# A change to a kernel

A Trainium2 kernel in raw Bass. Each change is traced through the code before it is run; then its result is given, and at the end why.

## The inputs

From the reference program:

~~~python
D_MODEL = 2048
BATCH = 1
SEQ = 256
DEPTH = 1
CHUNK = 64
D_MIX = D_MODEL
D_A = D_MIX // 2
D_B = D_MIX - D_A
GROUP_DIM = 64
N_GROUPS_A = D_A // GROUP_DIM
N_GROUPS_B = D_B // GROUP_DIM
CONV_A_WIDTH = 3
CONV_B_WIDTH = 31
D_IN = 3 * D_A + 2 * D_B
D_FF = 4 * D_MODEL
EPS = 1e-6
HEAD_DIM = 128
H_A = 4
H_B = 6
H_C = 6
N_HEADS = H_A + H_B + H_C
H_SOFT = H_B + H_C
MIX_WIDTH = N_HEADS * HEAD_DIM
N_BRANCH = 3
D_FF_2 = -(-(8 * D_MODEL) // (3 * 256)) * 256
Q_BLOCK = 128
MOBA_BLOCK = 256
MOBA_TOPK = 3
MOBA_Q_CHUNK = 32
DILATIONS = ((128, 1), (512, 4), (2048, 16))
BAND_BLOCK = 128
N_BUCKETS = 32
MAX_DISTANCE = 2048
RMS_EPS = 1e-6
NEG_INF = -1e30
_drawn_inputs = setup_inputs
def setup_inputs(seed=0):
    out = dict(first_inputs(seed))
    for name, value in second_inputs(seed + 1).items():
        if name != "x":
            out[name + "_2"] = value
    return out
def setup_inputs(seed=0):
    import zlib
    import numpy as np
    out = dict(_drawn_inputs(seed))
    spreads = {}
    factors = {'ln_b_gain': 5.358,
     'ln_b_bias': 6.458,
     'mix_post_gain': 3.519,
     'mlp_pre_gain': 4.043,
     'mlp_post_gain': 4.452,
     'g_mix_2': 8.0,
     'q_gain_2': 8.0,
     'k_gain_2': 8.0,
     'g_ffn_2': 6.31}
    for name, (base, spread) in spreads.items():
        noise = np.random.default_rng([zlib.crc32(name.encode()), seed]).standard_normal(out[name].shape)
        drawn = base * np.exp(spread * noise) if base else spread * noise
        out[name] = __import__('jax').numpy.asarray(drawn.astype(out[name].dtype))
    for name, factor in factors.items():
        out[name] = (out[name] * factor).astype(out[name].dtype)
    return out
~~~

## The kernel

This version passes the check below. Parts that the changes do not touch are left out, as marked.

~~~python
from contextlib import ExitStack
import concourse.bass as bass
import numpy as np
from concourse import mybir
F32 = mybir.dt.float32
F32R = mybir.dt.float32r
U16 = mybir.dt.uint16
ACT = mybir.ActivationFunctionType
ALU = mybir.AluOpType
AX = mybir.AxisListType
P = 128
D = 2048
S = 256
TT = S // P
W = 512
NCH = D // W
RING = 4
KS = 2
KT = D // P
SPU = KT // KS
EPS = 1e-6
D_A = D // 2
K_A, K_B = 3, 31
# ... lines 24 to 28 left out
SUM_RING, ADD_RING = 4, 3
FF1 = 4 * D
FF2 = 5632
NH = 16
# ... lines 33 to 36 left out
G_MIXPRE, G_MLPPRE, G_MIX2, G_FFN2 = 0, 16, 32, 48
G_CBIAS, G_LNG, G_LNB, G_CONVA = 64, 72, 80, 88
# ... lines 39 to 41 left out
U_IN, U_OUT, U_MLP, U_QK, U_V, U_G0, U_B0, U_J, U_OUT2, U_FF = 0, 10, 14, 46, 54, 58, 61, 64, 82, 86
G_IN, G_OUT, G_MLP, G_QK, G_V, G_G0, G_B0, G_J, G_OUT2, G_FF = 0, 80, 112, 368, 432, 464, 488, 496, 592, 624
# ... lines 44 to 53 stand in the diff
def build_program(nc, t):
    ctx = ExitStack()
    with ctx:
        base = -(-nc.sbuf_base // 32) * 32
        ctx.enter_context(nc.sbuf_tensor("arena", [P, 207 * 256], F32))
        def at(name, kb, shape, dt=F32):
            return nc.alloc_sbuf_tensor_at(name, shape, dt, offset=base + int(kb * 1024))
# ... lines 61 to 67 left out
        a_hi = at("a_hi", 48, [P, KT, S], F32R)
        a_lo = at("a_lo", 64, [P, KT, S], F32R)
        b_hi = at("b_hi", 80, [P, KT, S], F32R)
        b_lo = at("b_lo", 96, [P, KT, S], F32R)
# ... lines 72 to 86 left out
        dg = at("dg", 170, [P, TT, P])
        yb = at("yb", 153.5, [P, CT, S])
        tap_sum = [at("tap_sum0", 88, [P, 4, S]), at("tap_sum1", 92, [P, 4, S]),
# ... lines 90 to 98 stand in the diff
        gain = at("gain", 176, [P, D])
        gate = at("gate", 176, [P, 3, TT, W])
        ev = at("ev", 188, [P, 2, TT, W])
        zz = at("zz", 196, [P, TT, W])
# ... lines 103 to 113 left out
        cols = at("cols", 201.5, [P, 3 * P])
# ... lines 115 to 120 left out
        qkg = at("qkg", 206.125, [P, 2 * NH])
# ... lines 122 to 131 left out
        tp = ps("tp", [P, 2, W])
# ... lines 133 to 139 left out
        evacuated = sem("evacuated")
        turned = sem("turned")
        split_hi = sem("split_hi")
        split_lo = sem("split_lo")
        took = sem("took")
        z_ready = sem("z_ready")
        planes_ready = sem("planes_ready")
        planes_turned = sem("planes_turned")
        join_done = sem("join_done")
# ... lines 149 to 166 left out
        h_ready = sem("h_ready")
# ... lines 168 to 188 left out
        wide_zero = sem("wide_zero")
# ... lines 190 to 194 left out
        w_in2 = t["w_in_2"][0].rearrange("(k p) n -> p k n", p=P)
        w_br = t["w_branch_2"][0].rearrange("(k p) n -> p k n", p=P)
        w_out2 = t["w_out_2"][0].rearrange("(k p) n -> p k n", p=P)
# ... lines 198 to 235 left out
        def _(sp):
            def load(s, g, src):
                ring = s % RING
                if g is not None:
                    sp.wait_ge(lo_ready, g - RING + 1)
# ... lines 241 to 252 stand in the diff
                sp.dma_start(h[:, :, c], x_v[:, :, c]).then_inc(x_in[c], 16)
                load(c, None, w_in[:, ks(c), IN_COLS[0]:IN_COLS[0] + W])
# ... lines 255 to 257 left out
            for r0, name, n in small:
                src = t[name][0]
                src = (src.rearrange("(c p) -> c p", p=P) if len(src.shape) == 1
                       else src.rearrange("k (c p) -> (k c) p", p=P))
                sp.dma_start(rows[r0:r0 + n, 0, :], src).then_inc(rows_in, 16)
            taps = t["conv_b_w"][0].rearrange("k (c p) -> (k c) p", p=P)
            for i in range(2):
                sp.dma_start(rows[0:124, 1 + i, :], taps[124 * i:124 * (i + 1), :]).then_inc(rows_in, 16)
            sp.dma_start(rows[0:H_SOFT, 3, :], t["q_gain_2"][0]).then_inc(rows_in, 16)
            sp.dma_start(rows[H_SOFT:2 * H_SOFT, 3, :], t["k_gain_2"][0]).then_inc(rows_in, 16)
            sp.dma_start(onehot[:, :], t["onehot"]).then_inc(line_in, 16)
            sp.dma_start(lmask[:, :], t["lmask"]).then_inc(line_in, 16)
            sp.dma_start(relb[:, :], t["rel_bias_2"]).then_inc(line_in, 16)
# ... lines 271 to 275 left out
            with sp.Fori(0, NCH // 2) as j:
                src = w_out[:, :, bass.ds(sp.snap(j * (2 * W)), 2 * W)]
                for i in range(2 * SPU):
                    part, unit, s = i // SPU, i // RING % 2, i % RING
                    load(i, G_OUT + j * (2 * SPU) + i,
                         src[:, ks(part * RING + s), unit * W:(unit + 1) * W])
            for b in range(FF1 // D):
# ... lines 283 to 323 stand in the diff
                            src = w_gu[:, ks(s), c0:c0 + W]
                        else:
                            c0 = (v - 2 * NCH) * W
                            src = w_dn2[:, b * KT + KS * s:b * KT + KS * s + KS, c0:c0 + W]
# ... lines 328 to 334 stand in the diff
                    load(g, g, w_gu[:, ks(s), c0:c0 + W])
            for j in range(NCH):
                for s in range(6):
                    g = G_DN3 + 6 * j + s
                    load(g, g, w_dn2[:, 2 * KT + KS * s:2 * KT + KS * s + KS, j * W:(j + 1) * W])
            for j in range(NCH):
                sp.wait_ge(h_ready, 3 * NCH + j + 1)
                sp.dma_start(out_v[:, :, j], h[:, :, j]).then_inc(out_stored, 16)
            sp.wait_ge(out_stored, 16 * NCH)
        @block.tensor
        def _(pe):
            def slots(g0, u, s_from, s_to, hi, lo, split0=None, n=SPU, k0=0, ring0=0, pair=0):
                if s_from == 0 and not (isinstance(u, int) and u < 2):
                    pe.wait_ge(evacuated, u - 1)
                for s in range(s_from, s_to):
                    if split0 is not None:
                        pe.wait_ge(split_lo, split0 + s + 1)
                    pe.wait_ge(lo_ready, g0 + (s + 1))
                    ring = (ring0 + s) % RING
                    for k in range(KS):
                        kt = k0 + KS * s + k
                        for tk in range(TT):
                            out = acc[:, pair, tk, :]
                            xh, xl = (part[:, kt, tk * P:(tk + 1) * P] for part in (hi, lo))
                            wh, wl = w_hi[:, ring, k, :], w_lo[:, ring, k, :]
                            nc.tensor.matmul(out, xh, wl, start=s == 0 and k == 0, stop=False)
                            nc.tensor.matmul(out, xh, wh, start=False, stop=False)
                            mm = nc.tensor.matmul(out, xl, wh, start=False,
                                                  stop=s == n - 1 and k == KS - 1)
                    mm.then_inc(slot_used, 1)
            def turn(src, need, free=None, banks=turn_banks[0]):
                pe.wait_ge(*need)
                for g in range(2):
                    if free is not None:
                        pe.wait_ge(free[0], free[1] + g)
                    for k in range(2):
                        for tk in range(TT):
                            c = (2 * g + k) * P
                            tr = nc.tensor.transpose(
                                banks[g][:, (2 * k + tk) * P:(2 * k + tk + 1) * P],
                                src[:, tk, c:c + P], ident[:, :])
                    tr.then_inc(turned, 1)
            def turn_residual(g, u, need, split0):
                for c in range(NCH):
                    free = (split_lo, split0 + 2 * c - 3) if c > 1 else None
# ... lines 380 to 440 left out
            def mlp_block(b, chunks_too):
# ... lines 442 to 450 left out
                for j in range(NCH):
                    gj = g + (NCH + j) * SPU
                    split0 = sp_ if j == 0 else None
                    slots(gj, u + (NCH + j), 0, SPU, b_hi, b_lo, split0=split0, pair=j % 2)
            mlp_block(0, True)
            for b in range(1, FF1 // D):
                mlp_block(b, False)
            turn_residual(G_QK, U_QK, [(h_ready, NCH + c + 1) for c in range(NCH)], S_N2)
            pe.wait_ge(split_lo, S_N2 + SPU)
            for i in range(NCH):
                for p_ in range(2):
# ... lines 462 to 468 stand in the diff
                return qkT[:, NH + n, :]
            def attend(n):
                if n < NH:
                    if n == 0:
                        pe.wait_ge(took, K_QK + 16)
# ... lines 474 to 520 left out
            def branches(g, u, ring0, pair0):
                s0 = 0
                for b, n in enumerate(BR_SLOTS):
                    slots(g + s0, u + b, 0, n, b_hi, b_lo, n=n, k0=KS * s0, ring0=ring0 + s0,
                          pair=(pair0 + b) % 2)
                    s0 += n
            pe.wait_ge(split_lo, S_O + NH)
            branches(G_B0, U_B0, 0, U_B0 % 2)
# ... lines 529 to 556 stand in the diff
                    kw = dict(split0=split0, n=down_slots, pair=j % 2, ring0=j * down_slots)
                    slots(gd + j * down_slots, ud + j, 0, 2, b_hi, b_lo, **kw)
                    if j == 0 and b == 2:
                        turn(zz, (z_ready, z + pairs))
                    slots(gd + j * down_slots, ud + j, 2, down_slots, b_hi, b_lo, **kw)
# ... lines 562 to 565 left out
        def _(act):
            def ticks(g0, s_from, s_to, ring0=0):
                for s in range(s_from, s_to):
                    ring = (ring0 + s) % RING
                    if isinstance(g0, int):
                        act.wait_ge(landed[ring], 16 * ((g0 + s) // RING + 1))
                        if g0 + s >= RING:
                            act.wait_ge(slot_used, g0 + s - RING + 1)
                    else:
                        act.wait_ge(landed[ring], g0 * 4 + 16 * (s // RING + 1))
                        act.wait_ge(slot_used, g0 + (s - RING + 1))
                    nc.scalar.activation(w_hi[:, ring], raw[:, ring], ACT.Copy).then_inc(hi_ready, 1)
            def evacuate(pair, used, dst, n=None, func=ACT.Copy):
# ... lines 579 to 582 left out
                for tk in range(TT):
                    a_ = nc.scalar.activation(dst[:, tk], acc[:, pair, tk], func,
                                              scale=rs[:, n, tk:tk + 1])
                a_.then_inc(evacuated, 1)
            def split(turned0, dst, k0, gain0=None, banks=turn_banks[0]):
                for g in range(2):
                    act.wait_ge(turned, turned0 + (g + 1))
                    if gain0 is None:
                        nc.scalar.activation(dst[:, bass.ds(k0 + 2 * g, 2), :].rearrange(
                            "p k s -> p (k s)"), banks[g], ACT.Copy).then_inc(split_hi, 1)
                        continue
                    for k in range(2):
                        kt = k0 + 2 * g + k
                        a_ = nc.scalar.activation(dst[:, kt, :], banks[g][:, k * S:(k + 1) * S],
# ... lines 597 to 616 stand in the diff
                        act.wait_ge(squared, before + (tk - 1))
                    nc.scalar.activation(junk[:, tk], src[:, tk], ACT.Square,
                                         accum_out=ssq[:, n, tk, c:c + 1]).then_inc(squared, 1)
# ... lines 620 to 629 left out
            def scale_taps():
                for i, (half_, k) in enumerate(SCALED):
                    act.wait_ge(took, 2 * half_ + 2)
                    p_ = i // 2
                    if i % 2 == 0:
                        dst = tap_sum[p_ % SUM_RING]
                        if p_ >= SUM_RING:
                            act.wait_ge(pair_added, p_ - SUM_RING + 1)
                    else:
                        dst = tap_add[p_ % ADD_RING]
# ... lines 640 to 642 left out
                    for q in range(4):
                        c = 4 * half_ + q
                        a_ = nc.scalar.activation(dst[:, q, :], gT[:, c, k:k + S],
# ... lines 646 to 657 left out
            def take_product(i):
                dst, pad, c0 = (gT, K_B - 1, 4 * i) if i < 2 else (cvT, K_A - 1, 4 * (i - 2))
# ... lines 660 to 666 left out
            for u in range(10):
# ... lines 668 to 692 left out
                if u >= 8:
                    for g in range(2):
                        act.wait_ge(ya, 2 * (u - 8) + g + 1)
                        k0 = 4 * (u - 8) + 2 * g
# ... lines 697 to 699 left out
            for c in range(CT):
                if c % 4 == 0:
                    act.wait_ge(ln_dve, 6 + c // 4)
                nc.scalar.activation(yb[:, c, :], convb[:, c, :], ACT.Silu,
                                     scale=cols[:, G_LNG + c:G_LNG + c + 1],
# ... lines 705 to 711 left out
            for j in range(NCH):
# ... lines 713 to 722 left out
                act.wait_ge(evacuated, U_OUT + j + 1)
                squares(1, j, ev[:, j % 2], 8 + 2 * j)
            def residual(n, g, turned0, gain0, before):
# ... lines 726 to 730 left out
                for c in range(NCH):
                    squares(n, c, h[:, :, c], before + 2 * c)
            residual(2, G_MLP, T_N1, G_MLPPRE, 16)
            def mlp_block(b, last=False):
                g = G_MLP + b * (2 * NCH * SPU)
# ... lines 736 to 743 stand in the diff
                    first = isinstance(b, int) and b + j == 0
                    unit_ticks(j, RING if first else 0, SPU)
                    act.wait_ge(rs_ok, 3)
                    act.wait_ge(z_ready, b * NCH + (4 + j))
                    act.wait_ge(ev_read, b * NCH + 4)
                    evacuate(j % 2, g + (j + 1) * SPU, ev[:, j % 2], 2)
                for j in range(NCH):
                    unit_ticks(NCH + j, 0, SPU - (last and j == NCH - 1))
                    act.wait_ge(z_ready, b * NCH + 8)
# ... lines 753 to 761 left out
            with act.Fori(0, NCH) as i:
                for p_ in range(2):
                    g = G_QK + i * (2 * SPU) + p_ * SPU
                    ticks(g, SPU, SPU + RING)
                    act.wait_ge(rs_ok, 5)
# ... lines 767 to 779 stand in the diff
                    act.wait_ge(att_dve, att_dve_at["sum", n - 1])
                    nc.scalar.activation(x0[:, :], x0[:, :], ACT.Exp).then_inc(att_act, 1)
                elif H_STICK < n <= NH:
                    act.wait_ge(turned, T_ATT + n)
                    act.wait_ge(valued, n - 1)
                    nc.scalar.activation(pT[:, :], tp[:, (n - 1) % 2, 0:3 * P], ACT.Copy
                                         ).then_inc(took, 1)
                if n >= 2:
                    act.wait_ge(valued, n - 1)
                    nc.scalar.activation(b_hi[:, n - 2, :], po[:, 0:S], ACT.Copy).then_inc(split_hi, 1)
# ... lines 790 to 818 left out
            def merge(g, mstep0, z0, pair0):
                s0 = 0
                for b, n in enumerate(BR_SLOTS):
                    ticks(g, RING + s0, RING + s0 + n)
                    s0 += n
                    act.wait_ge(z_ready, z0)
                    if b == 2:
                        act.wait_ge(mstep, mstep0 + 1)
                    p_ = (pair0 + b) % 2
                    evacuate(p_, g + s0, ev[:, p_])
            for b in range(3):
                act.wait_ge(evacuated, U_B0)
                nc.scalar.activation(gate[:, b], gate[:, b], ACT.Sigmoid).then_inc(gated, 1)
            merge(G_B0, 0, 28, U_B0 % 2)
# ... lines 833 to 863 stand in the diff
                    act.wait_ge(rs_ok, 6)
                    if j % 2 == 0:
                        act.wait_ge(z_ready, z + j // 2)
# ... lines 867 to 872 left out
                for j in range(NCH):
# ... lines 874 to 881 left out
                    act.wait_ge(z_ready, z + pairs)
                    if j > 1:
                        if last:
                            act.wait_ge(h_ready, 3 * NCH + j - 1)
# ... lines 886 to 892 stand in the diff
        def _(dve):
            def tick(g0, s, ring0=0):
                ring = (ring0 + s) % RING
                dve.wait_ge(hi_ready, g0 + (s + 1))
                nc.vector.tensor_tensor(w_lo[:, ring], raw[:, ring], w_hi[:, ring].bitcast(F32),
                                        ALU.subtract).then_inc(lo_ready, 1)
            def ticks(g0, s_from, s_to):
                for s in range(s_from, s_to):
                    tick(g0, s)
            def split(split0, hi, lo, k0, gain0=None, banks=turn_banks[0]):
                for g in range(2):
                    dve.wait_ge(split_hi, split0 + (g + 1))
                    if gain0 is None:
                        hi_, lo_ = (x[:, bass.ds(k0 + 2 * g, 2), :].rearrange("p k s -> p (k s)")
                                    for x in (hi, lo))
                        nc.vector.tensor_tensor(lo_, banks[g], hi_.bitcast(F32), ALU.subtract
                                                ).then_inc(split_lo, 1)
                        continue
                    for k in range(2):
                        kt = k0 + 2 * g + k
                        v = nc.vector.scalar_tensor_tensor(
                            lo[:, kt, :], banks[g][:, k * S:(k + 1) * S],
# ... lines 915 to 932 stand in the diff
                dve.wait_ge(ssum, 2 * n + 1)
                nc.vector.tensor_scalar(ms[:, n, :], ms[:, n, :], 1.0 / D, EPS, ALU.mult, ALU.add
                                        ).then_inc(ssum, 1)
            nc.vector.memset(qkg[:, :], 1.0).then_inc(step0, 1)
            dve.wait_ge(cols_T, 1)
            nc.vector.tensor_copy(cols[:, 0:KT], sc[:, 0:KT]).then_inc(cols_ok, 1)
# ... lines 939 to 1127 left out
            mean_square(2, 24)
            def mlp_block(b, last=False):
                g, u = G_MLP + b * (2 * NCH * SPU), U_MLP + b * (2 * NCH)
# ... lines 1131 to 1137 stand in the diff
                    first = isinstance(b, int) and b + j == 0
                    unit_ticks(j, RING if first else 0, SPU)
                    dve.wait_ge(evacuated, u + (j + 1))
                    if first:
                        dve.wait_ge(turned, T_N1)
                    else:
# ... lines 1144 to 1150 stand in the diff
                    unit_ticks(NCH + j, 0, SPU - (last and j == NCH - 1))
                    if last and j:
                        dve.wait_ge(squared, b * (2 * NCH) + (24 + 2 * j))
                        gained(j - 1)
                    dve.wait_ge(evacuated, u + (NCH + j + 1))
# ... lines 1156 to 1163 left out
            mean_square(3, 56)
            residual(3, G_QK, S_N2, G_MIX2, True)
            mean_square(4, 64)
            with dve.Fori(0, NCH) as i:
                for p_ in range(2):
# ... lines 1169 to 1175 stand in the diff
                                            ).then_inc(qstep, 1)
                    dve.wait_ge(qstep, v0 + 1)
                    nc.vector.reduce_sum(qss[:, :], heads, AX.X).then_inc(qstep, 1)
                    dve.wait_ge(qstep, v0 + 2)
                    nc.vector.tensor_scalar(qms[:, :], qss[:, :], 1.0 / P, EPS, ALU.mult, ALU.add
                                            ).then_inc(qstep, 1)
                    tick(g, SPU + RING)
                    dve.wait_ge(qpool, i * 2 + (p_ + 1))
# ... lines 1184 to 1189 stand in the diff
                    v.then_inc(att_dve, 1)
                def behind(stage, m):
                    dve.wait_ge(att_dve, att_dve_at[stage, m])
# ... lines 1193 to 1195 left out
                if 1 <= n <= H_STICK:
                    dve.wait_ge(turned, T_ATT + n)
                    step(nc.vector.tensor_tensor(x0[:, :], x1[:, :], tp[:, (n - 1) % 2, 0:3 * P],
                                                 ALU.add))
                if n >= 2:
                    dve.wait_ge(split_hi, S_O + n - 1)
# ... lines 1202 to 1225 left out
                elif n < NH:
# ... lines 1227 to 1249 left out
                    dve.wait_ge(turned, T_ATT + n)
                    for i, (a_, b_) in enumerate(parts):
                        step(nc.vector.tensor_scalar(x2[:, a_:b_], x1[:, a_:b_], rden[:, i:i + 1],
                                                     None, ALU.mult))
            for u in range(U_V, U_B0):
                for s in range(RING if u == U_V else 0, SPU):
# ... lines 1256 to 1262 stand in the diff
                    s0 += n
# ... lines 1264 to 1269 stand in the diff
                    nc.vector.tensor_tensor(e_, gate[:, b], e_, ALU.mult).then_inc(mstep, 1)
# ... lines 1271 to 1305 stand in the diff
                    if j % 2 == 0:
                        continue
                    dve.wait_ge(evacuated, u + (j + 1))
                    dve.wait_ge(planes_ready, 2 * X_FF + b * (2 * NCH) + (j - 1))
                    nc.vector.tensor_tensor(zz[:, :, :], ev[:, 0], ev[:, 1], ALU.mult
                                            ).then_inc(z_ready, 1)
# ... lines 1312 to 1318 stand in the diff
                    if j == 0 and not last:
                        ticks(g, RING + s0, RING + s0 + 3)
                        lo_of(pairs - 1)
# ... lines 1322 to 1325 left out
                    dve.wait_ge(evacuated, u + (2 * pairs + j + 1))
                    if last:
                        dve.wait_ge(folded, j + 1)
                        nc.vector.tensor_tensor(h[:, :, j], h[:, :, j], ev[:, j % 2], ALU.add
                                                ).then_inc(h_ready, 1)
                    else:
# ... lines 1332 to 1338 stand in the diff
        def _(pool):
            nc.gpsimd.memset(mean_w[:, :], 1.0 / D_A)
# ... lines 1341 to 1347 left out
            def root(n):
                pool.wait_ge(ssum, 2 * n + 2)
                nc.gpsimd.tensor_tensor(rs[:, n, :], ms[:, n, :], half[:, :], ALU.pow
                                        ).then_inc(rs_ok, 1)
# ... lines 1352 to 1368 left out
            for m in range(H_SOFT):
                pool.wait_ge(evacuated, U_MLP + m + 2)
# ... lines 1371 to 1374 left out
            root(4)
            with pool.Fori(0, NCH) as i:
                for p_ in range(2):
                    pool.wait_ge(qstep, i * 6 + (NCH + 3 * p_ + 3))
                    nc.gpsimd.tensor_tensor(
# ... lines 1380 to 1386 stand in the diff
            pool.wait_ge(line_out, 16 * (H_SOFT + 1))
            for m in range(H_SOFT):
                if m >= 2:
# ... lines 1390 to 1398 stand in the diff
    far = np.minimum(16 + np.floor(np.log(d / 16) / np.log(2048 / 16) * 16).astype(np.int64), 31)
    bucket = np.where(dist < 16, np.maximum(dist, 0), far)
# ... lines 1401 to 1431 left out
~~~

## The check

Each version is built for the chip and then run in the instruction-level simulator with its race detector on. The run must end, and the outputs must be finite and agree with the reference within bounds. A version can fail by a data race, a semaphore race, a deadlock, NaN or inf, wrong values, a read of memory that it has not written, or a refusal by the build. The simulator fills memory that was never written with NaN and refuses most reads of bytes that still belong to an earlier tile.

## Change 1, to the kernel above

~~~diff
--- before.py
+++ after.py
@@ -44,10 +44,10 @@
 G_FF3 = G_FF + 192
 G_DN3 = G_FF3 + 48
 G_END = G_DN3 + 24
-T_X, T_IN, T_N1, T_N2, T_QK, T_ATT, T_M, T_N3, T_FF = 0, 8, 20, 28, 36, 52, 68, 76, 84
+T_X, T_IN, T_N1, T_N2, T_ATT, T_FF = 0, 8, 20, 28, 36, 52
 S_X, S_YA, S_YB, S_N1, S_MLP, S_N2, S_O, S_M, S_N3, S_FF = 0, 8, 12, 16, 24, 56, 64, 80, 88, 96
 K_QK, K_ATT = 8, 24
-X_MLP, X_FF = 0, 16
+X_MLP, X_QK, X_M, X_N3, X_FF = 0, 16, 24, 28, 32
 IN_COLS = [3 * D_A, 4 * D_A, 3 * D_A + W, 4 * D_A + W, D_A, 2 * D_A, D_A + W, 2 * D_A + W, 0, W]
 ATT_SLOTS = (7, 11, 15, 18, 22, 25, 27, 30, 32, 35, 37, 39, 42, 44, 47, 49, 52, 54)
 BR_SLOTS = (H_STICK // KS, H_BLOCK // KS, H_DIL // KS)
@@ -90,9 +90,11 @@
                    at("tap_sum2", 104, [P, 4, S]), at("tap_sum3", 108, [P, 4, S])]
         tap_add = [at("tap_add0", 124, [P, 4, S]), at("tap_add1", 171, [P, 4, S]),
                    at("tap_add2", 184, [P, 4, S])]
-        planes = at("planes", 144, [P, TT, 2, W], U16)
-        planesT = at("planesT", 148, [P, 2, 4, S], U16)
-        joined = at("joined", 152, [P, 4, S])
+        planes, planesT, joined = {}, {}, {}
+        for stage, kb in (("ff", 144), ("qk", 176), ("mix", 112)):
+            planes[stage] = at(f"planes_{stage}", kb, [P, TT, 2, W], U16)
+            planesT[stage] = at(f"planesT_{stage}", kb + 4, [P, 2, 4, S], U16)
+            joined[stage] = at(f"joined_{stage}", kb + 8, [P, 4, S])
         qkT = at("qkT", 144, [P, 2 * NH, S])
         m_hi = at("m_hi", 144, [P, KT, S], F32R)
         m_lo = at("m_lo", 160, [P, KT, S], F32R)
@@ -241,12 +243,12 @@
                 sp.dma_start(raw[:, ring, 0:src.shape[1]], src).then_inc(landed[ring], 16)
             def ks(s):
                 return slice(KS * s, KS * s + KS)
-            def turn_planes(n):
+            def turn_planes(n, stage):
                 for tk in range(TT):
                     sp.wait_ge(planes_ready, 2 * n + tk + 1)
                     sp.dma_start(
-                        planesT.rearrange("p t k s -> p (t k) s")[:, :, tk * P:(tk + 1) * P],
-                        planes[:, tk].rearrange("p t c -> p (t c)"), transpose=True
+                        planesT[stage].rearrange("p t k s -> p (t k) s")[:, :, tk * P:(tk + 1) * P],
+                        planes[stage][:, tk].rearrange("p t c -> p (t c)"), transpose=True
                     ).then_inc(planes_turned, 16)
             sp.dma_start(ident[:, :], t["ident"]).then_inc(ident_in, 16)
             for c in range(NCH):
@@ -283,41 +285,47 @@
                 g = G_MLP + b * (2 * NCH * SPU)
                 for v in range(2 * NCH):
                     if 0 <= v - 2 < NCH:
-                        turn_planes(X_MLP + b * NCH + v - 2)
+                        turn_planes(X_MLP + b * NCH + v - 2, "ff")
                     for s in range(SPU):
                         c0 = v % NCH * W
                         src = (w_up[:, ks(s), b * D + c0:b * D + c0 + W] if v < NCH
                                else w_down[:, b * KT + KS * s:b * KT + KS * s + KS, c0:c0 + W])
                         load(s, g + v * SPU + s, src)
-            with sp.Fori(0, 3 * NCH) as j:
-                src = w_in2[:, :, bass.ds(sp.snap(j * W), W)]
+            for v in range(3 * NCH):
                 for s in range(SPU):
-                    load(s, G_QK + j * SPU + s, src[:, ks(s)])
+                    if s == 2 and 2 <= v < 2 * NCH + 2:
+                        turn_planes(X_QK + v - 2, "qk")
+                    load(s, G_QK + v * SPU + s, w_in2[:, ks(s), v * W:(v + 1) * W])
             for b in range(3):
                 for s in range(SPU):
                     g = G_G0 + b * SPU + s
                     load(g, g, w_in2[:, ks(s), (3 + b) * D:(3 + b) * D + W])
             for s in range(SPU):
                 load(s, G_B0 + s, w_br[:, ks(s), 0:W])
-            with sp.Fori(1, NCH) as j:
+            for j in range(1, NCH):
                 g = G_J - 4 * SPU + j * (4 * SPU)
-                col = sp.snap((j - 1) * W)
                 for b in range(3):
-                    src = w_in2[:, :, (3 + b) * D + W:(4 + b) * D][:, :, bass.ds(col, W)]
                     for s in range(SPU):
-                        load(s, g + (b * SPU + s), src[:, ks(s)])
-                src = w_br[:, :, W:][:, :, bass.ds(col, W)]
+                        if (b, s) == (1, 1):
+                            turn_planes(X_M + j - 1, "mix")
+                        c0 = (3 + b) * D + j * W
+                        load(s, g + (b * SPU + s), w_in2[:, ks(s), c0:c0 + W])
                 for s in range(SPU):
-                    load(s, g + (3 * SPU + s), src[:, ks(s)])
-            with sp.Fori(0, NCH) as j:
-                src = w_out2[:, :, bass.ds(sp.snap(j * W), W)]
+                    load(s, g + (3 * SPU + s), w_br[:, ks(s), j * W:(j + 1) * W])
+            for j in range(NCH):
                 for s in range(SPU):
-                    load(s, G_OUT2 + j * SPU + s, src[:, ks(s)])
+                    if (j, s) == (1, 1):
+                        turn_planes(X_M + 3, "mix")
+                    if j > 1 and s == 0:
+                        turn_planes(X_N3 + j - 2, "mix")
+                    load(s, G_OUT2 + j * SPU + s, w_out2[:, ks(s), j * W:(j + 1) * W])
             for b in range(2):
                 g = G_FF + b * (3 * NCH * SPU)
                 for v in range(3 * NCH):
+                    if b == 0 and v < 2:
+                        turn_planes(X_N3 + 2 + v, "mix")
                     if v % 2 and 3 <= v < 2 * NCH + 3:
-                        turn_planes(X_FF + b * NCH + (v - 3) // 2)
+                        turn_planes(X_FF + b * NCH + (v - 3) // 2, "ff")
                     for s in range(SPU):
                         if v < 2 * NCH:
                             c0 = v % 2 * FF2 + b * D + v // 2 * W
@@ -328,7 +336,7 @@
                         load(s, g + v * SPU + s, src)
             for j in range(6):
                 if j in (3, 5):
-                    turn_planes(X_FF + 2 * NCH + (j - 3) // 2)
+                    turn_planes(X_FF + 2 * NCH + (j - 3) // 2, "ff")
                 for s in range(SPU):
                     g = G_FF3 + j * SPU + s
                     c0 = 2 * D + (j // 2) * W + (j % 2) * FF2
@@ -462,7 +470,6 @@
                     g, u = G_QK + i * (2 * SPU) + p_ * SPU, U_QK + i * 2 + p_
                     slots(g, u, SPU - 2, SPU, a_hi, a_lo, pair=p_)
                     slots(g + SPU, u + 1, 0, SPU - 2, a_hi, a_lo, pair=p_ ^ 1)
-                    turn(zz, (z_ready, i * 2 + (21 + p_)), (took, i * 4 + (K_QK + 2 * p_ - 1)))
             def q_of(n):
                 return qkT[:, n, :]
             def k_of(n):
@@ -529,28 +536,17 @@
             for j in range(1, NCH):
                 g, u = G_J - 4 * SPU + j * (4 * SPU), U_J - 6 + j * 6
                 for b in range(3):
-                    slots(g + b * SPU, u + b, 0, 2, a_hi, a_lo, pair=b % 2)
-                    if b == 0:
-                        turn(zz, (z_ready, j + 28), (split_lo, S_M - 3 + j * 2))
-                    slots(g + b * SPU, u + b, 2, SPU, a_hi, a_lo, pair=b % 2)
+                    slots(g + b * SPU, u + b, 0, SPU, a_hi, a_lo, pair=b % 2)
                 branches(g + 3 * SPU, u + 3, 0, 1)
             for j in range(NCH):
                 split0 = S_M if j == 0 else None
-                slots(G_OUT2 + j * SPU, U_OUT2 + j, 0, 2, m_hi, m_lo, split0=split0, pair=j % 2)
-                if j == 0:
-                    turn(zz, (z_ready, 32), (split_lo, S_M + 5))
-                else:
-                    turn(h[:, :, j - 1, :], (h_ready, 2 * NCH + j), (split_lo, S_N3 + 2 * j - 3))
-                slots(G_OUT2 + j * SPU, U_OUT2 + j, 2, SPU, m_hi, m_lo, split0=split0, pair=j % 2)
+                slots(G_OUT2 + j * SPU, U_OUT2 + j, 0, SPU, m_hi, m_lo, split0=split0, pair=j % 2)
             def ff_block(b, pairs, down_slots):
                 g, u = G_FF + b * (3 * NCH * SPU), U_FF + b * (3 * NCH)
                 z, sp_ = 32 + b * NCH, S_FF + b * (2 * NCH)
                 for j in range(2 * pairs):
                     split0 = S_N3 if b == 0 and j == 0 else None
-                    slots(g + j * SPU, u + j, 0, 2, a_hi, a_lo, split0=split0, pair=j % 2)
-                    if split0 is not None:
-                        turn(h[:, :, 3, :], (h_ready, 3 * NCH), (split_lo, S_N3 + 5))
-                    slots(g + j * SPU, u + j, 2, SPU, a_hi, a_lo, split0=split0, pair=j % 2)
+                    slots(g + j * SPU, u + j, 0, SPU, a_hi, a_lo, split0=split0, pair=j % 2)
                 gd, ud = g + 2 * pairs * SPU, u + 2 * pairs
                 for j in range(NCH):
                     split0 = sp_ if j == 0 else None
@@ -597,20 +593,28 @@
                                                   ACT.Copy,
                                                   scale=cols[:, gain0 + kt:gain0 + kt + 1])
                     a_.then_inc(split_hi, 1)
-            def join_planes(n, lo_done, dst, k0):
+            def join_planes(n, stage, free):
                 act.wait_ge(planes_turned, 32 * (n + 1))
-                act.wait_ge(split_lo, lo_done)
+                act.wait_ge(*free)
                 for q in range(2):
                     nc.scalar.activation(
-                        joined[:, 2 * q:2 * q + 2, :].rearrange("p k s -> p (k s)").bitcast(
+                        joined[stage][:, 2 * q:2 * q + 2, :].rearrange("p k s -> p (k s)").bitcast(
                             U16).rearrange("p (s t) -> p t s", t=2),
-                        planesT[:, :, 2 * q:2 * q + 2, :].rearrange("p t k s -> p t (k s)"),
+                        planesT[stage][:, :, 2 * q:2 * q + 2, :].rearrange("p t k s -> p t (k s)"),
                         ACT.Copy).then_inc(join_done, 1)
+            def round_joined(n, stage, dst, k0, gain0=None):
                 for q in range(2):
                     act.wait_ge(join_done, 2 * n + q + 1)
-                    nc.scalar.activation(dst[:, k0 + 2 * q:k0 + 2 * q + 2, :],
-                                         joined[:, 2 * q:2 * q + 2, :], ACT.Copy
-                                         ).then_inc(split_hi, 1)
+                    if gain0 is None:
+                        nc.scalar.activation(dst[:, bass.ds(k0 + 2 * q, 2), :],
+                                             joined[stage][:, 2 * q:2 * q + 2, :], ACT.Copy
+                                             ).then_inc(split_hi, 1)
+                        continue
+                    for k in (2 * q, 2 * q + 1):
+                        a_ = nc.scalar.activation(dst[:, k0 + k, :], joined[stage][:, k, :],
+                                                  ACT.Copy,
+                                                  scale=cols[:, gain0 + k0 + k:gain0 + k0 + k + 1])
+                    a_.then_inc(split_hi, 1)
             def squares(n, c, src, before):
                 for tk in range(TT):
                     if not (isinstance(before, int) and before + tk < 2):
@@ -736,8 +740,9 @@
                 def unit_ticks(v, s_from, s_to):
                     if 1 <= v <= NCH:
                         ticks(g, RING + v * SPU, RING + v * SPU + 3)
-                        join_planes(X_MLP + b * NCH + (v - 1), S_MLP + b * (2 * NCH) + 2 * (v - 1),
-                                    b_hi, 4 * (v - 1))
+                        n = X_MLP + b * NCH + (v - 1)
+                        join_planes(n, "ff", (split_lo, S_MLP + b * (2 * NCH) + 2 * (v - 1)))
+                        round_joined(n, "ff", b_hi, 4 * (v - 1))
                         s_from = 3
                     ticks(g, RING + v * SPU + s_from, RING + v * SPU + s_to)
                 for j in range(NCH):
@@ -767,13 +772,16 @@
                     act.wait_ge(z_ready, i * 2 + (20 + p_))
                     evacuate(p_, g + SPU, ev[:, p_], 4)
                     ticks(g, SPU + RING, 2 * SPU)
+                    n = X_QK + i * 2 + p_
+                    join_planes(n, "qk", (took, i * 4 + (K_QK + 2 * p_)))
                     for q in range(2):
-                        act.wait_ge(turned, T_QK + 2 * p_ + q + 1 + i * 4)
+                        act.wait_ge(join_done, 2 * n + q + 1)
                         for k in range(2):
                             head = i * 8 + (4 * p_ + 2 * q + k)
                             a_ = nc.scalar.activation(
                                 qkT[:, bass.ds(head, 1), :].rearrange("p k s -> p (k s)"),
-                                tp[:, q, k * S:(k + 1) * S], ACT.Copy, scale=qkg[:, bass.ds(head, 1)])
+                                joined["qk"][:, 2 * q + k, :], ACT.Copy,
+                                scale=qkg[:, bass.ds(head, 1)])
                         a_.then_inc(took, 1)
             def attend(n):
                 if 1 <= n <= H_STICK:
@@ -833,31 +841,41 @@
             with act.Fori(1, NCH) as j:
                 g = G_J - 4 * SPU + j * (4 * SPU)
                 for b in range(3):
-                    ticks(g, RING + b * SPU, RING + b * SPU + 2)
+                    ticks(g, RING + b * SPU, RING + b * SPU + 3)
                     if b == 0:
-                        split(T_M - 2 + j * 2, m_hi, j * 4 - 4)
-                    ticks(g, RING + b * SPU + 2, RING + (b + 1) * SPU)
+                        join_planes(X_M - 1 + j, "mix", (split_lo, S_M - 2 + j * 2))
+                        round_joined(X_M - 1 + j, "mix", m_hi, j * 4 - 4)
+                    ticks(g, RING + b * SPU + 3, RING + (b + 1) * SPU)
                     act.wait_ge(z_ready, j + 28)
                     evacuate(b % 2, g + (b + 1) * SPU, gate[:, b], 4, ACT.Sigmoid)
                 merge(g + 3 * SPU, j * 4, j + 28, 1)
+            def turn_mid(c):
+                join_planes(X_N3 + c, "mix", (split_lo, S_M + 8 + 2 * c))
+                round_joined(X_N3 + c, "mix", a_hi, 4 * c, G_FFN2)
+                squares(5, c, h[:, :, c], 64 + 2 * c)
             for j in range(NCH):
                 g = G_OUT2 + j * SPU
-                ticks(g, RING, RING + 2)
+                ticks(g, RING, RING + 3)
                 if j == 0:
-                    split(T_M + 6, m_hi, 12)
-                ticks(g, RING + 2, RING + SPU)
+                    join_planes(X_M + 3, "mix", (split_lo, S_M + 6))
+                    round_joined(X_M + 3, "mix", m_hi, 12)
+                else:
+                    turn_mid(j - 1)
+                ticks(g, RING + 3, RING + SPU)
                 act.wait_ge(z_ready, 32)
                 if j > 1:
                     act.wait_ge(h_ready, 2 * NCH + j - 1)
                 evacuate(j % 2, g + SPU, ev[:, j % 2])
-                split(T_N3 + 2 * j, a_hi, 4 * j, G_FFN2)
-                squares(5, j, h[:, :, j], 64 + 2 * j)
             def ff_block(g, b, pairs, down_slots, last):
                 z, r = 32 + b * NCH, 4 + 16 + b * NCH
                 def join(n):
-                    join_planes(X_FF + b * NCH + n, S_FF + b * (2 * NCH) + 2 * n, b_hi, 4 * n)
+                    join_planes(X_FF + b * NCH + n, "ff",
+                                (split_lo, S_FF + b * (2 * NCH) + 2 * n))
+                    round_joined(X_FF + b * NCH + n, "ff", b_hi, 4 * n)
                 for j in range(2 * pairs):
                     ticks(g, RING + j * SPU, RING + j * SPU + 3)
+                    if b == 0 and j == 0:
+                        turn_mid(3)
                     if j and j % 2 == 0:
                         join(j // 2 - 1)
                     ticks(g, RING + j * SPU + 3, RING + (j + 1) * SPU)
@@ -886,7 +904,7 @@
                         else:
                             act.wait_ge(ev_read, r + (j - 1))
                     evacuate(j % 2, g + s0, ev[:, j % 2])
-            with act.Fori(0, 2) as b:
+            for b in range(2):
                 ff_block(G_FF + b * (3 * NCH * SPU), b, NCH, SPU, False)
             ff_block(G_FF3, 2, 3, 6, True)
         @block.vector
@@ -915,18 +933,26 @@
                             cols[:, gain0 + kt:gain0 + kt + 1], hi[:, kt, :].bitcast(F32),
                             ALU.mult, ALU.subtract)
                     v.then_inc(split_lo, 1)
-            def part_planes(n, z):
-                dve.wait_ge(z_ready, z)
+            def part_planes(stage, src, ready):
+                dve.wait_ge(*ready)
                 for tk in range(TT):
-                    nc.vector.tensor_copy(planes[:, tk], zz[:, tk].bitcast(U16).rearrange(
+                    nc.vector.tensor_copy(planes[stage][:, tk], src[:, tk].bitcast(U16).rearrange(
                         "p (c t) -> p t c", t=2)).then_inc(planes_ready, 1)
-            def split_joined(split0, hi, lo, k0):
+            def split_joined(split0, stage, hi, lo, k0, gain0=None):
                 for q in range(2):
                     dve.wait_ge(split_hi, split0 + (q + 1))
-                    nc.vector.tensor_tensor(lo[:, k0 + 2 * q:k0 + 2 * q + 2, :],
-                                            joined[:, 2 * q:2 * q + 2, :],
-                                            hi[:, k0 + 2 * q:k0 + 2 * q + 2, :].bitcast(F32),
-                                            ALU.subtract).then_inc(split_lo, 1)
+                    if gain0 is None:
+                        nc.vector.tensor_tensor(lo[:, bass.ds(k0 + 2 * q, 2), :],
+                                                joined[stage][:, 2 * q:2 * q + 2, :],
+                                                hi[:, bass.ds(k0 + 2 * q, 2), :].bitcast(F32),
+                                                ALU.subtract).then_inc(split_lo, 1)
+                        continue
+                    for k in (2 * q, 2 * q + 1):
+                        v = nc.vector.scalar_tensor_tensor(
+                            lo[:, k0 + k, :], joined[stage][:, k, :],
+                            cols[:, gain0 + k0 + k:gain0 + k0 + k + 1],
+                            hi[:, k0 + k, :].bitcast(F32), ALU.mult, ALU.subtract)
+                    v.then_inc(split_lo, 1)
             def mean_square(n, count):
                 dve.wait_ge(squared, count)
                 nc.vector.reduce_sum(ms[:, n, :], ssq[:, n], AX.X).then_inc(ssum, 1)
@@ -1131,7 +1157,8 @@
                 def unit_ticks(v, s_from, s_to):
                     if 1 <= v <= NCH:
                         ticks(g, RING + v * SPU, RING + v * SPU + 3)
-                        split_joined(S_MLP + b * (2 * NCH) + 2 * (v - 1), b_hi, b_lo, 4 * (v - 1))
+                        split_joined(S_MLP + b * (2 * NCH) + 2 * (v - 1), "ff", b_hi, b_lo,
+                                     4 * (v - 1))
                         s_from = 3
                     ticks(g, RING + v * SPU + s_from, RING + v * SPU + s_to)
                 for j in range(NCH):
@@ -1144,7 +1171,7 @@
                         dve.wait_ge(planes_ready, 2 * X_MLP + b * (2 * NCH) + 2 * j)
                     nc.vector.scalar_tensor_tensor(zz[:, :, :], ev[:, j % 2], 0.0, ev[:, j % 2],
                                                    ALU.max, ALU.mult).then_inc(z_ready, 1)
-                    part_planes(X_MLP + b * NCH + j, b * NCH + (4 + j + 1))
+                    part_planes("ff", zz, (z_ready, b * NCH + (4 + j + 1)))
                 if isinstance(b, int) and b == 0:
                     dve.wait_ge(wide_zero, 1)
                 for j in range(NCH):
@@ -1169,7 +1196,7 @@
                     g = G_QK + i * (2 * SPU) + p_ * SPU
                     ticks(g, SPU, SPU + RING)
                     dve.wait_ge(evacuated, U_QK + p_ + 1 + i * 2)
-                    dve.wait_ge(turned, T_QK + 2 * p_ + i * 4)
+                    dve.wait_ge(planes_ready, i * 4 + (2 * X_QK + 2 * p_))
                     heads = zz.rearrange("p t (g d) -> p (t g) d", d=P)
                     v0 = i * 6 + (NCH + 3 * p_)
                     nc.vector.tensor_tensor(zz[:, :, :], ev[:, p_], ev[:, p_], ALU.mult
@@ -1184,6 +1211,7 @@
                     nc.vector.tensor_tensor(heads, ev[:, p_].rearrange("p t (g d) -> p (t g) d", d=P),
                                             qrs[:, :].unsqueeze(2).to_broadcast([P, 8, P]), ALU.mult
                                             ).then_inc(z_ready, 1)
+                    part_planes("qk", zz, (z_ready, i * 2 + (21 + p_)))
                     ticks(g, SPU + RING + 1, 2 * SPU)
             def attend(n):
                 def step(v):
@@ -1256,7 +1284,7 @@
                     tick(G_V + (u - U_V) * SPU, RING + s)
                     for n in att_points(u, s):
                         attend(n)
-            def merge(g, u, mstep0, pair0):
+            def merge(g, u, mstep0, pair0, j):
                 s0 = 0
                 for b, n in enumerate(BR_SLOTS):
                     ticks(g, RING + s0, RING + s0 + n)
@@ -1264,6 +1292,7 @@
                     e_ = ev[:, (pair0 + b) % 2]
                     dve.wait_ge(evacuated, u + (b + 1))
                     if b == 0:
+                        dve.wait_ge(planes_ready, j * 2 + 2 * X_M)
                         nc.vector.tensor_tensor(zz[:, :, :], gate[:, b], e_, ALU.mult
                                                 ).then_inc(mstep, 1)
                         continue
@@ -1271,35 +1300,41 @@
                     dve.wait_ge(mstep, mstep0 + 2 * b)
                     v = nc.vector.tensor_tensor(zz[:, :, :], zz[:, :, :], e_, ALU.add)
                     v.then_inc(*((z_ready, 1) if b == 2 else (mstep, 1)))
+                part_planes("mix", zz, (z_ready, j + 29))
             dve.wait_ge(gated, 3)
-            merge(G_B0, U_B0, 0, U_B0 % 2)
+            merge(G_B0, U_B0, 0, U_B0 % 2, 0)
             with dve.Fori(1, NCH) as j:
                 g, u = G_J - 4 * SPU + j * (4 * SPU), U_J - 6 + j * 6
                 for b in range(3):
-                    ticks(g, RING + b * SPU, RING + b * SPU + 2)
+                    ticks(g, RING + b * SPU, RING + b * SPU + 3)
                     if b == 0:
-                        split(S_M - 2 + j * 2, m_hi, m_lo, j * 4 - 4)
-                    ticks(g, RING + b * SPU + 2, RING + (b + 1) * SPU)
-                merge(g + 3 * SPU, u + 3, j * 4, 1)
+                        split_joined(S_M - 2 + j * 2, "mix", m_hi, m_lo, j * 4 - 4)
+                    ticks(g, RING + b * SPU + 3, RING + (b + 1) * SPU)
+                merge(g + 3 * SPU, u + 3, j * 4, 1, j)
             for j in range(NCH):
                 g = G_OUT2 + j * SPU
-                ticks(g, RING, RING + 2)
+                ticks(g, RING, RING + 3)
                 if j == 0:
-                    split(S_M + 6, m_hi, m_lo, 12)
-                ticks(g, RING + 2, RING + SPU)
+                    split_joined(S_M + 6, "mix", m_hi, m_lo, 12)
+                else:
+                    split_joined(S_N3 + 2 * j - 2, "mix", a_hi, a_lo, 4 * j - 4, G_FFN2)
+                ticks(g, RING + 3, RING + SPU)
                 dve.wait_ge(evacuated, U_OUT2 + j + 1)
                 nc.vector.tensor_tensor(h[:, :, j], h[:, :, j], ev[:, j % 2], ALU.add
                                         ).then_inc(h_ready, 1)
-                split(S_N3 + 2 * j, a_hi, a_lo, 4 * j, G_FFN2)
-            mean_square(5, 72)
+                part_planes("mix", h[:, :, j], (h_ready, 2 * NCH + j + 1))
             def ff_block(g, u, b, pairs, down_slots, last):
                 def lo_of(n):
-                    split_joined(S_FF + b * (2 * NCH) + 2 * n, b_hi, b_lo, 4 * n)
+                    split_joined(S_FF + b * (2 * NCH) + 2 * n, "ff", b_hi, b_lo, 4 * n)
                 for j in range(2 * pairs):
                     ticks(g, RING + j * SPU, RING + j * SPU + 3)
+                    if b == 0 and j == 0:
+                        split_joined(S_N3 + 6, "mix", a_hi, a_lo, 12, G_FFN2)
                     if j and j % 2 == 0:
                         lo_of(j // 2 - 1)
                     ticks(g, RING + j * SPU + 3, RING + (j + 1) * SPU)
+                    if b == 0 and j == 0:
+                        mean_square(5, 72)
                     if last and 1 <= j <= NCH:
                         nc.vector.tensor_tensor(h[:, :, j - 1], h[:, :, j - 1], wide[:, :, j - 1],
                                                 ALU.add).then_inc(folded, 1)
@@ -1312,7 +1347,7 @@
                     if last and j == 2 * pairs - 1:
                         split(S_FF + b * (2 * NCH) + (j - 1), b_hi, b_lo, 2 * (j - 1))
                     else:
-                        part_planes(X_FF + b * NCH + j // 2, b * NCH + (32 + j // 2 + 1))
+                        part_planes("ff", zz, (z_ready, b * NCH + (32 + j // 2 + 1)))
                 s0 = 2 * pairs * SPU
                 for j in range(NCH):
                     hi_ = RING + s0 + down_slots - (RING if last and j == NCH - 1 else 0)
@@ -1332,7 +1367,7 @@
                         nc.vector.tensor_tensor(wide[:, :, j], wide[:, :, j], ev[:, j % 2], ALU.add
                                                 ).then_inc(ev_read, 1)
             dve.wait_ge(wide_zero, 2)
-            with dve.Fori(0, 2) as b:
+            for b in range(2):
                 ff_block(G_FF + b * (3 * NCH * SPU), U_FF + b * (3 * NCH), b, NCH, SPU, False)
             ff_block(G_FF3, U_FF + 6 * NCH, 2, 3, 6, True)
         @block.gpsimd
@@ -1380,7 +1415,7 @@
                         qrs[:, :], qms[:, :],
                         qexp[:, bass.ds(i * 2 + p_, 1), :].rearrange("p u g -> p (u g)"),
                         ALU.pow).then_inc(qpool, 1)
-            pool.wait_ge(turned, T_ATT)
+            pool.wait_ge(planes_ready, 2 * X_M)
             pool.dma_start(cnt[:, :], t["cnt"]).then_inc(consts_in, 16)
             pool.dma_start(past[:, :], t["past"]).then_inc(consts_in, 16)
             pool.dma_start(tri[:, :], t["tri"]).then_inc(consts_in, 16)
@@ -1390,9 +1425,9 @@
                     pool.wait_ge(att_dve, att_dve_at["logits", H_STICK + m - 2])
                 src = bass.AP(t["skew_dram"].tensor, m * P * LINE + P - 1, [[LINE - 1, P], [1, S]])
                 pool.dma_start(bias[:, m % 2, :], src).then_inc(bias_in[m % 2], 16)
-            pool.wait_ge(evacuated, U_B0 + 1)
+            root(5)
+            pool.wait_ge(split_lo, S_N3 + 8)
             nc.gpsimd.memset(wide[:, :, :, :], 0.0).then_inc(wide_zero, 1)
-            root(5)
 def tables():
     dist = 255 - np.arange(LINE)
     d = np.maximum(dist, 1).astype(np.float64)
~~~

### Trace

**Step 1. The hunks in order.**
- Constants: T_QK, T_M and T_N3 go; T_ATT=36, T_FF=52. X_QK=16, X_M=24, X_N3=28, X_FF=32.
- Buffers: planes, planesT and joined become "ff" at 144 KB, "qk" at 176, "mix" at 112, with 4 KB for each part.
- SP: `turn_planes(n, stage)`. QK, J, OUT2 and FF loads are unrolled, with transposing DMAs placed among them.
- PE: `turn` calls are removed from QK, J, OUT2 and the first FF unit.
- ACT: `join_planes` takes a `free` wait, and `round_joined` is new. QK heads come from `joined["qk"]`. `turn_mid` takes over the N3 split.
- DVE: `part_planes(stage, src, ready)` and `split_joined` with gain are new. There are new zz guards in QK and merge. `mean_square(5, 72)` moves into `ff_block`.
- Both FF loops are unrolled in Python.
- Pool: the constants wait on `planes_ready`. `root(5)` moves ahead of the memset of `wide`, whose wait becomes `split_lo, S_N3 + 8`.

**Step 2. Numbering.** MLP uses n=0..15, QK 16..23, M 24..27, N3 28..31, FF from 32. Each n gives 2 `planes_ready`, 32 `planes_turned` and 2 `join_done`. `turned` loses QK's 16, M's 8 and N3's 8: 84-32=52=T_FF, and T_ATT=52-16=36. The counts agree.

**Step 3. Does QK hang on SP's turn?** For unit v, ACT joins n=16+v after ticking unit v+1 through slot 7. SP issues that turn at unit v+2, `s == 2`, after loading slots 0 and 1. Slot 1 needs the low part of (v+1, 5). DVE produces it in `ticks(g, SPU + RING + 1, 2 * SPU)`, right after `part_planes`, without waiting for the join. v=0 turns at load unit 2, v=4 at unit 6, v=7 at unit 9, and `2 <= v < 2 * NCH + 2` covers all eight. There is no cycle here.

**Step 4. Reuse of the QK buffers.** Could DVE overwrite planes n while DMA n-1 reads them? DVE first waits for the evacuation of unit n. ACT issues that evacuation after `act.wait_ge(planes_turned, 32 * (n + 1))` for n-1. For planesT, ACT has also waited on `join_done` for n-1 before that evacuation, so DMA n follows the reads. For `joined`, join n waits `took` ≥ 8+2(n-16), which is 8, 16 and 22 at the first, a middle and the last trip; these are exactly the preceding counts. The zz guard starts at 32=2*X_QK, the MLP total.

**Step 5. The 176 KB region.** The qk set fills 176..188, the bytes of `gate`, and ends where `ev` begins. Gates are written by ACT after its `join_done` waits for the last join, so they follow it. What hidden line buffers or constants use this range is left out. The pool wait of 48=2*X_M says that DVE's last reads of zz and ev are done, but not that the last transpose is; the placement of `cnt`, `past` and `tri` is not printed.

**Step 6. Mix in the J loop.** For j=1, ACT joins n=24 after ticks g+4..g+6. SP's turn stands at (1,1), after load g+8. That load needs `lo_ready` g+5, and DVE's matching three ticks reach g+7. j=2 and j=3 shift by 32 slots. `free` values are 80, 82, 84, then 86 at OUT2, against S_M=80. DVE has split n-1 before it writes planes n in `merge`. The zz guards of 48, 50, 52 and 54 match. These waits are all reachable.

**Step 7. OUT2.** At j=0, X_M+3 is turned after load (1,0), which needs the low part of (0,4), already ticked. For j=1, 2, 3, `turn_mid(0..2)` needs turns that SP places at OUT2 2, OUT2 3 and FF v=0. Each sits after load slot 7 of the current unit, which needs only slot 3's low part. `turn_mid(3)` takes the turn at FF v=1. `squares` reads h after `planes_turned`, which follows `h_ready`. The `free` values 88+2c equal S_N3+2c.

**Step 8. Operands.** The plane copies and joins are SBUF to SBUF. The transposes are issued from SP in a 2-byte dtype, with 128 partitions and an SBUF destination, as the Trainium skill's page on DMA: Bandwidth & Descriptors requires. All printed transposes share the SP stream, so the corruption between two streams does not arise from them. `memset` of `wide` stays in SBUF.

**Step 9. Does the moved mean reach the root?** DVE finishes OUT2 j=3 with `part_planes("mix", h[:, :, j], (h_ready, 12))`. At that point `split_lo` is S_N3+6=94: three splits of two at j=1, 2, 3. `ssum` stands at 10, from statistics 0 to 4.

The next DVE instruction is the retained line `dve.wait_ge(wide_zero, 2)`, standing before `for b in range(2)` and so before any `ff_block` instruction.

The second increment of `wide_zero` comes from pool's `memset(wide[:, :, :, :], 0.0).then_inc(wide_zero, 1)`. In front of it pool now runs `root(5)`, whose first line is `pool.wait_ge(ssum, 2 * n + 2)`, that is 12. Then comes `pool.wait_ge(split_lo, S_N3 + 8)`, that is 96.

Who raises `ssum` from 10 to 12? `mean_square(5, 72)`, now inside `ff_block` at b=0, j=0 on DVE. Who raises `split_lo` from 94 to 96? `split_joined(S_N3 + 6, "mix", ...)`, also inside that block. Both lie behind the DVE wait on `wide_zero`.

**Step 10. Could anything open the cycle?** One earlier increment supports `dve.wait_ge(wide_zero, 1)` in the MLP; its line is left out. A further early increment would make the value 2 useless as a guard for the second clearing, and no printed line gives one. Other engines cannot produce `ssum` or `split_lo` in DVE's place in the printed code. DVE's queue is in order, so the later `mean_square` cannot pass the wait. In the old order `mean_square(5, 72)` stood before the wait and the memset needed only `evacuated`, so both sides were reachable.

The rest stops in turn: ACT reaches `turn_mid(3)` and cannot get `rs_ok` 6 for FF evacuation, and PE lacks FF slot 4's low weights, since DVE's FF ticks never start.

**Step 11. Weighing.** The cycle is DVE waiting for pool's memset while pool waits for DVE's later sum and split. It is met on every schedule at the entrance to FF. The unseen placements in step 5 leave a smaller possibility of an earlier race. The forecast is that the run stops in deadlock at `wide_zero` 2.

Verdict before the run: it deadlocks (chance of passing: 3 in 100).

### Result

The version deadlocked.

~~~text
DeadlockException: Deadlock detected!
simulate(): machine quiescent with 31 timeline(s) still parked — deadlock:
  core 0 I-10881: parked on SemWait { wait: SyncWait { sync_type: semaphore, id: 105, ant_name: Some("lo_ready"), wait_mode: sem_ge_imm, wait_value: Some(629), wait_reg: None }, receive_overhead_ns: 29 }
  core 0 I-1608: parked on SemWait { wait: SyncWait { sync_type: semaphore, id: 105, ant_name: Some("lo_ready"), wait_mode: sem_ge_imm, wait_value: Some(629), wait_reg: None }, receive_overhead_ns: 0 }
  core 0 I-17313: parked on SemWait { wait: SyncWait { sync_type: semaphore, id: 100, ant_name: Some("landed0"), wait_mode: sem_ge_imm, wait_value: Some(2544), wait_reg: None }, receive_overhead_ns: 4 }
  core 0 I-20715: parked on SemWait { wait: SyncWait { sync_type: semaphore, id: 164, ant_name: Some("wide_zero"), wait_mode: sem_ge_imm, wait_value: Some(2), wait_reg: None }, receive_overhead_ns: 11 }
  core 0 I-21549: parked on SemWai
~~~

## Trying a fix

Step 9 found it: the parked `wide_zero` wait for 2 is DVE's. `lo_ready` 629 is slot G_FF+4, awaited by PE and by SP's load 632; `landed0` 2544 is ACT awaiting load 632. The message is cut. The wait belongs before DVE's first FF accumulation into `wide`.

~~~diff
--- before.py
+++ after.py
@@ -1349,4 +1349,6 @@
                     else:
                         part_planes("ff", zz, (z_ready, b * NCH + (32 + j // 2 + 1)))
+                if b == 0:
+                    dve.wait_ge(wide_zero, 2)
                 s0 = 2 * pairs * SPU
                 for j in range(NCH):
@@ -1367,5 +1369,4 @@
                         nc.vector.tensor_tensor(wide[:, :, j], wide[:, :, j], ev[:, j % 2], ALU.add
                                                 ).then_inc(ev_read, 1)
-            dve.wait_ge(wide_zero, 2)
             for b in range(2):
                 ff_block(G_FF + b * (3 * NCH * SPU), U_FF + b * (3 * NCH), b, NCH, SPU, False)
~~~

DVE can now raise `split_lo` to 96 and `ssum` to 12, so pool reaches the memset before DVE waits for it ahead of the down loop. The first `wide` addition remains guarded, and no count or buffer moves. The remaining risk is a second fault in FF, or an overlap of `planes` buffers with tensors whose lines are left out; the printed counts point to a pass. Chance of passing: 83 in 100.

The patched version passed the check.

The pass confirms that DVE's first FF splits and mean no longer wait on the memset. That the first add into `wide` stays guarded follows from the lines; the patched version was not run on a chip. The patch cures the fault and gives up no part of the change. The first two `ff_block` calls are still unrolled. No printed line shows a second place to mend.

## Why change 1 failed

A wait must not stand, in one engine's in-order queue, ahead of the increments on which the awaited signal itself depends. The order of the printed waits and increments decides this. The queues of VectorE and GpSimdE, which holds the memset behind its own waits, are strict FIFO, as the Trainium skill's page "PSUM — Partial Sum Buffer" states, so a chip would hang too (not run).

Before the change, `mean_square(5, 72)` stood ahead of the wait and the memset needed only `evacuated`, `U_B0 + 1`.

The trace in hindsight. Step 9 decided it. Step 1 is wrong to list the FF loads among SP's newly unrolled loads: their `for b in range(2):` is an unchanged line, and only the QK, J and OUT2 loads lose a `Fori`. Step 10 puts ACT's stop in the wrong place: `rs_ok` 6 indeed never comes, but ACT does not get as far as that wait. It passes `turn_mid(3)`, then parks at slot 632 on `landed0`. PE's stop at FF slot 4 is right: 624+4+1 = 629. The result settles step 10's doubt about a hidden extra `wide_zero` increment. Step 5 rested on left-out placements; the pass of the patched version reports no race there.

To carry over. When a producer such as `mean_square` is moved into a later block, or another engine's increment gains a wait on it, check each wait that stands in front of the producer on the same in-order queue for a cycle.
